# A change to a kernel

A Trainium2 kernel in raw Bass. Each change is traced through the code before it is run; then its result is given, and at the end why.

## The inputs

From the reference program:

~~~python
D_MODEL = 1024
BATCH = 1
SEQ = 512
DEPTH = 1
DEC_BATCH = 1
DEC_SEQ = 1024
PAST_LEN = 128
HEAD_DIM = 64
N_HEADS = D_MODEL // HEAD_DIM
A_HEADS = N_HEADS // 2
A_KV_HEADS = 2
A_GROUP = A_HEADS // A_KV_HEADS
A_RADIUS = 128
B_HEADS = N_HEADS - A_HEADS
B_DILATIONS = ((128, 1), (512, 4), (2048, 16))
A_WIDTH = A_HEADS * HEAD_DIM
A_KV_WIDTH = A_KV_HEADS * HEAD_DIM
B_WIDTH = B_HEADS * HEAD_DIM
MIX_WIDTH = A_WIDTH + B_WIDTH
IN_WIDTH = A_WIDTH + 2 * A_KV_WIDTH + 3 * B_WIDTH
N_EXPERTS = 16
N_GROUPS = 4
EXPERTS_PER_GROUP = N_EXPERTS // N_GROUPS
TOP_K = 2
D_EXPERT = 256
D_SHARED = 256
DEEPNORM_ALPHA = (2 * DEPTH) ** 0.25
DEEPNORM_BETA = (8 * DEPTH) ** -0.25
LN_EPS = 1e-5
RMS_EPS = 1e-6
kernel_name = "hybrid_bidir_window_dilated_moe_encoder"
_drawn_inputs = setup_inputs
def setup_inputs(seed: int = 0) -> dict:
    key = jax.random.key(seed)
    ks = jax.random.split(key, 22)
    nrm = jax.random.normal
    f32 = jnp.float32
    col_scale = jnp.concatenate([
        jnp.ones((A_WIDTH + A_KV_WIDTH,), f32),
        jnp.full((A_KV_WIDTH,), DEEPNORM_BETA, f32),
        jnp.ones((2 * B_WIDTH,), f32),
        jnp.full((B_WIDTH,), DEEPNORM_BETA, f32)])
    return {
        "x_prompt": nrm(ks[0], (BATCH, SEQ, D_MODEL), f32),
        "x_sample": nrm(ks[1], (DEC_BATCH, DEC_SEQ, D_MODEL), f32),
        "w_in": nrm(ks[2], (DEPTH, D_MODEL, IN_WIDTH), f32) * D_MODEL ** -0.5 * col_scale,
        "sink_a": nrm(ks[3], (DEPTH, A_HEADS), f32),
        "norm_a": 1.0 + 0.02 * nrm(ks[4], (DEPTH, A_WIDTH), f32),
        "norm_b": 1.0 + 0.02 * nrm(ks[5], (DEPTH, B_WIDTH), f32),
        "w_out": nrm(ks[6], (DEPTH, MIX_WIDTH, D_MODEL), f32) * MIX_WIDTH ** -0.5 * DEEPNORM_BETA,
        "ln1_g": 1.0 + 0.02 * nrm(ks[7], (DEPTH, D_MODEL), f32),
        "ln1_b": 0.02 * nrm(ks[8], (DEPTH, D_MODEL), f32),
        "w_router": nrm(ks[9], (D_MODEL, N_EXPERTS), f32) * D_MODEL ** -0.5,
        "router_bias": 0.01 * nrm(ks[10], (N_EXPERTS,), f32),
        "w_gate": nrm(ks[11], (DEPTH, N_EXPERTS, D_MODEL, D_EXPERT), f32) * D_MODEL ** -0.5,
        "w_up": nrm(ks[12], (DEPTH, N_EXPERTS, D_MODEL, D_EXPERT), f32) * D_MODEL ** -0.5,
        "w_down": nrm(ks[13], (DEPTH, N_EXPERTS, D_EXPERT, D_MODEL), f32) * D_EXPERT ** -0.5 * DEEPNORM_BETA,
        "ws_gate": nrm(ks[14], (DEPTH, D_MODEL, D_SHARED), f32) * D_MODEL ** -0.5,
        "ws_up": nrm(ks[15], (DEPTH, D_MODEL, D_SHARED), f32) * D_MODEL ** -0.5,
        "ws_down": nrm(ks[16], (DEPTH, D_SHARED, D_MODEL), f32) * D_SHARED ** -0.5 * DEEPNORM_BETA,
        "ln2_g": 1.0 + 0.02 * nrm(ks[17], (DEPTH, D_MODEL), f32),
        "ln2_b": 0.02 * nrm(ks[18], (DEPTH, D_MODEL), f32),
    }
def setup_inputs(seed=0):
    import zlib
    import numpy as np
    out = dict(_drawn_inputs(seed))
    spreads = {}
    factors = {}
    for name, (base, spread) in spreads.items():
        noise = np.random.default_rng([zlib.crc32(name.encode()), seed]).standard_normal(out[name].shape)
        drawn = base * np.exp(spread * noise) if base else spread * noise
        out[name] = __import__('jax').numpy.asarray(drawn.astype(out[name].dtype))
    for name, factor in factors.items():
        out[name] = (out[name] * factor).astype(out[name].dtype)
    return out
~~~

## The kernel

This version passes the check below. Parts that the changes do not touch are left out, as marked.

~~~python
import numpy as np
import concourse.bass as bass
from concourse import mybir
from contextlib import ExitStack
FP32 = mybir.dt.float32
FP32R = mybir.dt.float32r
I32 = mybir.dt.int32
U32 = mybir.dt.uint32
ALU = mybir.AluOpType
ACT = mybir.ActivationFunctionType
AX = mybir.AxisListType
P = 128
D = 1024
KD = D // P
SEQS = ((0, 512), (512, 1024))
TOKENS = 1536
TILES = TOKENS // P
# ... lines 18 to 20 left out
NE = 16
# ... lines 22 to 28 left out
ST = 256
EARLY = 3
LATE = TOKENS // ST - EARLY
SLOT_TILES = (2 * TOKENS + NE * (ST - 1)) // ST // 2 * 2 + 2
# ... lines 33 to 40 left out
GROUPS = 9
LAST_GROUPS = 6
# ... lines 43 to 48 stand in the diff
    slopes = np.exp2(-8.0 * h / 16).astype(np.float32)
    p = np.arange(P)[:, None]
    hd8 = np.float32(8.0)
    def table(step, ok, slope, mult=None):
        t = -slope * np.abs(step).astype(np.float32)
        if mult is not None:
# ... lines 55 to 74 left out
def encoder_layer(nc, x, w_in, sink, norm_a, norm_b, w_out, ln1_g, ln1_b, w_router, router_bias,
# ... lines 76 to 79 left out
    x1_d = nc.dram_tensor("x1_scratch", (TOKENS, D), FP32, kind="Internal").ap()
    y_d = nc.dram_tensor("y_scratch", (SLOT_TILES * ST, D), FP32, kind="Internal").ap()
    ctx = ExitStack()
    with ctx:
        def isb(name, *shape):
            return ctx.enter_context(nc.sbuf_tensor(name, list(shape), I32))
# ... lines 86 to 117 left out
        two_i = isb("two_i", P, TILES, 2)
# ... lines 119 to 124 left out
        def split_pair(stack, name, words):
            return [stack.enter_context(nc.sbuf_tensor(name + part, [P, words], FP32R))
                    for part in ("_hi", "_lo")]
        def whole(t, w):
            return t[:].rearrange("p (k c) -> p k c", c=w)
        def plain(a):
            return a.bitcast(FP32)
        RAW = 2 * D + KD * D
# ... lines 133 to 167 left out
        with ExitStack() as phase:
# ... lines 169 to 174 left out
            c_work = phase.enter_context(nc.sbuf_tensor("c_work", [P, 12288], FP32))
            take, _ = cut(c_work)
            x1s = take(2, D)
            res = take(D)
            x1T = take(KD, P)
            odt = take(2, 3 * PAIRS * 2 * OW)
            om = take(2, D)
            xr = take(2, D)
# ... lines 183 to 190 left out
            bst = take(2, 6)
            mv = take(2, 2)
# ... lines 193 to 198 stand in the diff
        hx = take(2, 512)
        raw_gu = take(KD, 2 * DE)
        raw_d = take(2, D)
        slab = take(2, D)
        base = take(TILES, D)
        with ExitStack() as phase:
            r_work = phase.enter_context(nc.sbuf_tensor("r_work", [P, 2 * GU], FP32))
# ... lines 206 to 222 left out
            ej = take(SLOT_TILES)
            rq = take(2, TILES * 2)
# ... lines 225 to 234 stand in the diff
        move(2048)
        ln2g = take(D)
        ln2b = take(D)
        zb = take(D)
        zjunk = take(D)
        ob = slab
        zsum, minus_mean, mean_32, zvar, rstd2 = (tri[:, TILES * c:TILES * c + TILES] for c in range(5))
        bank = [ctx.enter_context(nc.psum_tensor(f"bank{b}", [P, 512], FP32)) for b in range(8)]
        names = """c_loaded x_ld0 x_ld1 xt_made xts_ready
            v_made v_ready vb_st0 vb_st1 proj_made proj_hi proj_ready dup_done dup_q ta_loaded t1_loaded t2_loaded
            v1_loaded v2_loaded qk_made biased exp_done pT_made pT_ready pv_made o_ready units_begun steps_begun steps_late zeros_ready y_zeroed
            o_st0 o_st1 o_st2 wo_loaded wr_loaded
            wv_ld0 wv_ld1 wv_hi wv_made xs_hi wraw_ld wq_hi wq_lo wo_hi wo_lo
# ... lines 248 to 258 stand in the diff
        for g in range(3):
            s0, L = SEQS[g > 0]
# ... lines 261 to 305 left out
        PLAN = proj_plan([(0, 5), (6, 11), (12, 17), (18, 24), (25, 31), (33, 41), (42, 51), (52, 61), (62, 71)])
        PLAN_LAST = proj_plan([(0, 5), (6, 11), (12, 16), (17, 21), (22, 25), (27, 31)])
# ... lines 308 to 310 left out
        def splits(last):
            end = group_end(PLAN_LAST if last else PLAN)
            return {end[0] + 2: 0} if last else {end[0] + 2: 0, end[3] + 2: 1, end[5] + 2: 2}
# ... lines 314 to 324 left out
                return u, i, last
            return (u - UNITS, i + 1, False) if not last else None
# ... lines 327 to 332 stand in the diff
        def _(sp):
            x_t = x.rearrange("(t p) d -> t p d", p=P)
# ... lines 335 to 340 left out
            def wait(sem, value):
                sp.wait_ge(S[sem], value)
                sp.sem_inc(S["steps_begun"], 1)
# ... lines 344 to 387 left out
            def dup(n, what, g, slot, keys):
                wait("proj_ready", n + 1)
                cols = slice(GT * g, GT * g + GT)
                for half in range(2):
                    rows = slice(HD * half, HD * half + HD)
                    for part in range(2):
                        src = plain(stage[part][rows, :])
# ... lines 395 to 511 left out
            def load_raw_gu(gate_w, up_w):
                sp.dma_start(raw_gu[:, :, 0:DE], gate_w.rearrange("(k p) f -> p k f", p=P)).then_inc(S["wg_ld"], 16)
                sp.dma_start(raw_gu[:, :, DE:2 * DE], up_w.rearrange("(k p) f -> p k f", p=P))\
                  .then_inc(S["wg_ld"], 16)
            def load_raw_d(w):
                sp.dma_start(raw_d, w.rearrange("(k p) n -> p k n", p=P)).then_inc(S["wd_ld"], 16)
# ... lines 518 to 537 left out
                c_step(t, t % 2, lambda d, t=t: 0 <= t + d < TILES)
            x1_two = x1_d.rearrange("(q h p) d -> q p h d", h=2, p=P)
# ... lines 540 to 548 stand in the diff
            first = sp.value_load(ej_i[0:1, 0:1], min_val=0, max_val=NE - 1)
            load_raw_gu(w_gate[first], w_up[first])
            sp.wait_ge(S["table_ready"], 1)
            more = sp.value_load(more_i[0:1, 0:1], min_val=MIN_PAIRS - 2, max_val=SLOT_TILES // 2 - 2)
            def load_d(j):
                e = sp.value_load(ej_i[0:1, bass.ds(j, 1)], min_val=0, max_val=NE - 1)
                sp.wait_ge(S["wd_lo"], j * 4 + 4)
                load_raw_d(w_down[e])
            def load_gu(j):
                e = sp.value_load(ej_i[0:1, bass.ds(j, 1)], min_val=0, max_val=NE - 1)
                sp.wait_ge(S["wg_lo"], j * KD + KD)
# ... lines 560 to 563 left out
            wait("wg_lo", (more * 2 + 5) * KD)
            load_raw_gu(ws_gate, ws_up)
            def load_late(n):
                wait("xgT_made", (more * 2 + (EARLY + 4 + n)) * 2)
                if n > 0:
                    sp.wait_ge(S["base_set"], 2 * (EARLY + n))
                for h in range(2):
                    sp.dma_start(xg[:, h, :], x1_d[ST * (EARLY + n) + P * h:ST * (EARLY + n) + P * h + P, :])\
                      .then_inc(S["late_ld"], 16)
# ... lines 573 to 575 left out
            wait("wd_lo", more * 8 + 20)
# ... lines 577 to 579 left out
            wait("wg_lo", (more * 2 + 6) * KD)
            sp.dma_start(ln2g, ln2_g.partition_broadcast(P)).then_inc(S["ln2_loaded"], 16)
            sp.dma_start(ln2b, ln2_b.partition_broadcast(P)).then_inc(S["ln2_loaded"], 16)
            out_st = (S["out_st0"], S["out_st1"])
            for t in range(TILES):
                sp.wait_ge(S["fin_ready"], t + 1)
# ... lines 586 to 589 left out
        def _(pe):
            def transposes(src, banks, sem):
                for c in range(KD):
                    last = nc.tensor.transpose(banks[c // 4][:, P * (c % 4):P * (c % 4) + P],
                                               src[:, P * c:P * c + P], ident)
                last.then_inc(sem, 1)
# ... lines 596 to 637 left out
            KEYS = {0: (3, 0), 24: (4, 2), 40: (6, 2)}
            QUERIES = {0: (1, 5), 8: (2, 5), 16: (3, 5), 24: (4, 5), 40: (5, 5), 56: (6, 5)}
            def qk(u, i, last):
                kind, half, q_hi, q_lo, k, n, tab, v = kinds[u]
                if u in KEYS:
                    first, per = KEYS[u]
                    pe.wait_ge(S["dup_done"], 64 * (first + (i * 3 if u else 0)))
                if u in QUERIES:
                    first, per = QUERIES[u]
                    pe.wait_ge(S["dup_q"], 128 * (first + i * 6))
# ... lines 648 to 652 left out
            def pT(u, i, last):
# ... lines 654 to 656 left out
                for c in sorted(range(len(v)), key=lambda c: -v[c][0]):
                    r = v[c][0]
                    end = nc.tensor.transpose(bank[2 + u % 2][0:r, P * c:P * c + P],
                                              prob[:, ring(u, last), at[c]:at[c] + r], ident)
                end.then_inc(S["pT_made"], 1)
            def pv(u, i):
# ... lines 663 to 669 left out
                for c, (r, rows) in enumerate(v):
                    end = nc.tensor.matmul(o, probT[0:r, u % 2, P * c:P * c + P], rows,
                                           start=c == 0, stop=c == len(v) - 1)
                if u % 4 == 3:
                    end.then_inc(S["pv_made"], 1)
# ... lines 675 to 682 left out
            def pair(i, last):
                for g in range(UNITS):
                    for u in ahead(g, last):
                        if (at := unit_at(u, i, last)) is not None:
                            qk(*at)
                    proj_steps(g, i, last)
                    if (at := unit_at(g + 1, i, last)) is not None:
# ... lines 690 to 700 left out
            def dxt(src, half, q, n):
                if n >= LATE0:
# ... lines 703 to 710 stand in the diff
                    pe.wait_ge(S["oT_lo"], TILES)
                if n == EARLY and half == 0:
                    pe.wait_ge(S["table_ready"], 1)
                transposes(src[:, half, :], bank[5:7] if n == 0 else bank[2:4], S["xgT_made"])
            def op(t, s, first=False, between=None):
                pe.wait_ge(S["oT_lo"], t + 1)
                if first:
# ... lines 718 to 721 left out
                if between is not None:
                    order.sort(key=lambda kc: kc[1])
                for k, c in order:
                    if between is not None and (k, c) == (0, 1):
                        between()
                    a, b = s * D + k * P, k * D + 512 * c
                    last = three(bank[c][:], oT_hi[:, a:a + P], oT_lo[:, a:a + P],
                                 wo_hi[:, b:b + 512], wo_lo[:, b:b + 512], k == 0, k == KD - 1)
                last.then_inc(S["op_made"], 1)
# ... lines 731 to 748 left out
            def c_step(t, s, ok, n):
# ... lines 750 to 756 left out
                if n == TILES - 2:
                    dxt(slab, 0, 0, 0)
# ... lines 759 to 768 left out
            def dgu(q, s, n, after=None):
                pe.wait_ge(S["xg_lo"], 2 * q + 2)
# ... lines 771 to 782 stand in the diff
                                     x_hi[:, k, :], x_lo[:, k, :], k == 0, k == KD - 1)
                    if f == 3:
                        last.then_inc(S["gx_made"], 1)
                    if after is not None:
                        after(f)
            def ddn(q, s, half, n):
                if half == 0:
                    pe.wait_ge(S["h_lo"], q + 1)
                    if n == 0 or EARLY <= n <= LATE0:
                        pe.wait_ge(S["wd_lo"], 4 if n == 0 else (q - (EARLY - 2)) * 4)
                if n > 0:
                    pe.wait_ge(S["y_read0" if half == 0 else "y_read1"], q)
                else:
                    pe.wait_ge(S["lg_ready"], TILES)
                for k in range(2):
                    for c in range(2):
                        a, b = s * 512 + k * 256 + half * P, k * D + 512 * c
                        last = three(bank[4 + 2 * half + c][:], h_hi[:, a:a + P], h_lo[:, a:a + P],
                                     wd_hi[:, b:b + 512], wd_lo[:, b:b + 512], k == 0, k == 1)
# ... lines 802 to 816 stand in the diff
                    ddn(q - 1, 1 - s, 0, n - 1)
                if not last:
                    dxt(src, 1, q + 1, n + 1)
                if down:
                    ddn(q - 1, 1 - s, 1, n - 1)
            pe.wait_ge(S["xg_lo"], 2)
            x1t(TILES - 2, 0, banks=bank[5:7])
# ... lines 824 to 827 left out
            pe.wait_ge(S["xg_lo"], 2 * EARLY)
# ... lines 829 to 835 left out
                                        start=False, stop=t == TILES - 1)
# ... lines 837 to 849 stand in the diff
            dxt(xg, 1, EARLY, EARLY)
# ... lines 851 to 857 left out
            for n in range(LATE):
                d_step(more * 2 + (EARLY + 4 + n), (n + 1) % 2, LATE0 + n)
            end = more * 2 + (EARLY + 4 + LATE - 1)
            for half in range(2):
                ddn(end, LATE % 2, half, LATE0 + LATE - 1)
        @block.scalar
        def _(act):
            def copy(o, i):
                return nc.scalar.activation(o, i, ACT.Copy)
            def two_banks(dst, banks, sem):
                copy(dst[:, 0:4, :], banks[0][:].rearrange("p (k c) -> p k c", c=P))
                copy(dst[:, 4:8, :], banks[1][:].rearrange("p (k c) -> p k c", c=P)).then_inc(sem, 1)
            vb_st = (S["vb_st0"], S["vb_st1"])
            for n, c in (("vb_st0", 16), ("vb_st1", 16), ("o_st0", 16), ("o_st1", 16), ("o_st2", 16),
                         ("y_st0", 16), ("y_st1", 16)):
                act.sem_inc(S[n], c)
# ... lines 874 to 916 left out
            STAGE_FREE = [("dup_q", 2), ("dup_q", 3), ("dup_done", 5), ("dup_q", 4), ("dup_done", 6),
                          ("dup_q", 5), ("dup_q", 6), ("dup_done", 7)]
            def stage_free(n, i):
                what, first = STAGE_FREE[n]
                if what == "dup_q":
                    act.wait_ge(S["dup_q"], 128 * (i * 6 + first))
                else:
                    act.wait_ge(S["dup_done"], 64 * (i * 3 + first))
# ... lines 925 to 941 left out
            def pair(i, last):
                end = group_end(PLAN_LAST if last else PLAN)
# ... lines 944 to 994 left out
            def high(dst, at, step, banks, sem):
                view = dst[:].rearrange("p (k c) -> p k c", c=step)[:, at // step:at // step + KD,
                                                                  at % step:at % step + P]
                copy(view[:, 0:4, :], banks[0][:].rearrange("p (k c) -> p k c", c=P))
                copy(view[:, 4:8, :], banks[1][:].rearrange("p (k c) -> p k c", c=P)).then_inc(sem, 1)
            def oT_high(t, s):
                act.wait_ge(S["oT_made"], t + 1)
                high(oT_hi, s * D, P, bank[5:7], S["oT_hi"])
# ... lines 1003 to 1005 left out
            def x1t(t, banks=bank[2:4]):
                act.wait_ge(S["x1T_made"], t + 1)
                two_banks(x1T, banks, S["x1T_ready"])
# ... lines 1009 to 1017 stand in the diff
                    norm(2, 0)
# ... lines 1019 to 1024 left out
                if ok(-3):
                    x1t(t - 3)
# ... lines 1027 to 1033 stand in the diff
                nc.scalar.activation(w[0][:, bass.ds(k * 512, 512)], raw_gu.rearrange("p k f -> p (k f)")
                                     [:, bass.ds(k * 512, 512)], ACT.Copy).then_inc(S["wg_hi"], 1)
# ... lines 1036 to 1045 left out
            act.wait_ge(S["wg_ld"], 32)
# ... lines 1047 to 1057 left out
            def gu_split(q, s, n):
                act.wait_ge(S["wg_ld"], (q - (EARLY - 2)) * 32)
# ... lines 1060 to 1062 left out
                act.wait_ge(S["gx_made"], q - 1)
                for k in range(KD):
                    gu_high(0, k, w_gu[gu_slot(s, n)])
            def dn_split(q, n):
                if n == 0:
                    act.wait_ge(S["wd_ld"], 16)
                    act.wait_ge(S["op_made"], TILES)
                else:
                    act.wait_ge(S["wd_ld"], (q - (EARLY - 2)) * 16)
                    act.wait_ge(S["dx_made"], 2 * q)
                flat = raw_d.rearrange("p k n -> p (k n)")
                for c in range(4):
                    copy(wd_hi[:, 512 * c:512 * c + 512], flat[:, 512 * c:512 * c + 512]).then_inc(S["wd_hi"], 1)
            def y_rows(q, half):
                act.wait_ge(S["dx_made"], 2 * q + half + 1)
                if half == 0:
                    act.wait_ge(S["gcol_ready"], q - (EARLY - 1))
                act.wait_ge(S["y_st0" if half == 0 else "y_st1"], (q - (EARLY - 1)) * 16)
                for c in range(2):
                    last = nc.scalar.activation(slab[:, half, 512 * c:512 * c + 512], bank[4 + 2 * half + c][:],
                                                ACT.Copy, scale=gcol[:, half:half + 1])
                last.then_inc(S["y_read0" if half == 0 else "y_read1"], 1)
                act.wait_ge(S["y_read0" if half == 0 else "y_read1"], q + 1)
                act.dma_start(y_t[2 * q + (half - 2 * EARLY)], slab[:, half, :])\
                   .then_inc(S["y_st0" if half == 0 else "y_st1"], 16)
            def base_set(tile, rows):
                for h in range(2):
                    nc.scalar.activation(base[:, 2 * tile + h, :], rows[:, h, :], ACT.Copy, scale=ALPHA)\
# ... lines 1091 to 1098 stand in the diff
                    gu_split(q + 1, 1 - s, n + 1)
                if n == 0:
                    dn_split(0, 0)
                    lg(TILES - 2)
                    x1t(TILES - 1, banks=bank[5:7])
# ... lines 1104 to 1115 stand in the diff
                    nc.scalar.activation(score.rearrange("p t e -> p (t e)"), logits.rearrange("p t e -> p (t e)"),
                                         ACT.Exp, scale=-1.0).then_inc(S["lgexp_done"], 1)
                if last:
                    act.wait_ge(S["wg_lo"], (q - (EARLY - 2)) * KD - (LATE - 1) * KD)
                    act.sem_inc(S["steps_late"], 1)
                    for t in range(2):
# ... lines 1122 to 1141 stand in the diff
                nc.scalar.activation(minus_mean[:, c], zsum[:, c], ACT.Copy, scale=-1.0 / D)
                nc.scalar.activation(mean_32[:, c], zsum[:, c], ACT.Copy, scale=-1.0 / D / 32)
# ... lines 1144 to 1150 stand in the diff
            x1t(TILES - 2, banks=bank[5:7])
            store_x1(TILES - 1, 1)
# ... lines 1153 to 1159 left out
            for n in range(LATE):
                d_step(more * 2 + (EARLY + 4 + n), (n + 1) % 2, LATE0 + n)
# ... lines 1162 to 1164 left out
        def _(dve):
# ... lines 1166 to 1171 left out
            def xt(t):
                dve.wait_ge(S["xs_hi"], t + 1)
                for c in range(2):
                    hi, lo = (whole(w, TOKENS)[:, 4 * c:4 * c + 4, t * P:t * P + P] for w in (xT_hi, xT_lo))
# ... lines 1176 to 1202 left out
            def bias(u, i, last):
# ... lines 1204 to 1210 left out
                dve.sem_inc(S["units_begun"], 1)
# ... lines 1212 to 1231 left out
            def pair(i, last):
                end = group_end(PLAN_LAST if last else PLAN)
# ... lines 1234 to 1263 left out
            def low(dst, hi, at, step, banks, sem):
                dv, hv = (a[:].rearrange("p (k c) -> p k c", c=step)[:, at // step:at // step + KD,
                                                                   at % step:at % step + P]
                          for a in (dst, hi))
                for c in range(2):
                    last = V.tensor_tensor(dv[:, 4 * c:4 * c + 4, :],
                                           banks[c][:].rearrange("p (k c) -> p k c", c=P),
                                           plain(hv[:, 4 * c:4 * c + 4, :]), ALU.subtract)
                last.then_inc(sem, 1)
# ... lines 1273 to 1275 left out
            def residual(t, s, n):
                dve.drain()
                dve.wait_ge(S["op_made"], t + 1)
# ... lines 1279 to 1309 left out
            def merge_factors(t, s):
# ... lines 1311 to 1313 left out
                V.tensor_tensor(mR[:, 0, :], mL[:, 0, :], mD[:, 3, :], ALU.add)
                V.tensor_tensor(mR[:, 1, :], mL[:, 1, :], mL[:, 2, :], ALU.add)
# ... lines 1316 to 1321 left out
            def merge_rows(t, s):
# ... lines 1323 to 1326 left out
                                mW[:, 2, :].unsqueeze(2).to_broadcast([P, 8, HD]), ALU.mult)
                V.tensor_tensor(om[:, s, 0:512].rearrange("p (h e) -> p h e", e=HD), heads(s)[:, 0, :, 0:HD],
# ... lines 1329 to 1337 stand in the diff
                if ok(2):
                    merge_max(t + 2, s, m * 16 + 32)
# ... lines 1340 to 1342 left out
                    merge_factors(t + 2, s)
                    merge_rows(t + 2, s)
# ... lines 1345 to 1351 stand in the diff
            bias(0, 0, False)
            bias(1, 0, False)
# ... lines 1354 to 1365 left out
            def gu_split(q, s, n):
                flat = raw_gu.rearrange("p k f -> p (k f)")
                w_hi, w_lo = w_gu[gu_slot(s, n)]
                for k in range(KD):
                    w = slice(512 * k, 512 * k + 512)
                    dve.wait_ge(S["wg_hi"], (q - (EARLY - 1)) * KD + (k + 1))
                    V.tensor_tensor(w_lo[:, w], flat[:, w], plain(w_hi[:, w]), ALU.subtract)\
                     .then_inc(S["wg_lo"], 1)
            def dn_split(q, n):
                flat = raw_d.rearrange("p k n -> p (k n)")
                for c in range(4):
                    w = slice(512 * c, 512 * c + 512)
                    dve.wait_ge(S["wd_hi"], c + 1 if n == 0 else (q - (EARLY - 1)) * 4 + (c + 1))
                    V.tensor_tensor(wd_lo[:, w], flat[:, w], plain(wd_hi[:, w]), ALU.subtract)\
                     .then_inc(S["wd_lo"], 1)
# ... lines 1381 to 1386 stand in the diff
                last.then_inc(S["y_read0" if half == 0 else "y_read1"], 1)
            def gated(q, s):
                dve.wait_ge(S["sg_ready"], q + 1)
                V.tensor_tensor(hx[:, s, :], sg[:, s, :], bank[1][:], ALU.mult).then_inc(S["hx_made"], 1)
            def h_low(q, s):
# ... lines 1392 to 1417 stand in the diff
                n = val.shape[1] * val.shape[2] // 4
                v4, c4, r4_ = (a.rearrange("p t e -> p (t e)").rearrange("p (n f) -> p n f", f=4)
                               for a in (val, tmp, rk))
                V.tensor_copy(r4_, start.unsqueeze(1).to_broadcast([P, n, 4]))
                for d in range(1, 4):
# ... lines 1423 to 1425 left out
                    V.tensor_tensor(r4_[:, :, d:4], r4_[:, :, d:4], c4[:, :, 0:4 - d], ALU.add)
# ... lines 1427 to 1431 left out
            def route_scores():
                V.memset(msk[:, TILES, :], 0.0)
                dve.wait_ge(S["lgexp_done"], 1)
                V.tensor_scalar(flat(score), flat(score), 1.0, None, ALU.add)
# ... lines 1436 to 1516 left out
            def route_done():
                dve.wait_ge(S["idm_made"], 1)
                V.tensor_copy(gtab, bank[2][:, COLS:2 * COLS])
                V.tensor_copy(idtab[:], bank[2][:, 0:COLS]).then_inc(S["table_ready"], 1)
            out_st = (S["out_st0"], S["out_st1"])
            def z_out(t, s):
                if t == 0:
                    dve.wait_ge(S["ln2_loaded"], 32)
                dve.wait_ge(S["z_rstd"], t + 1)
                if t > 1:
                    dve.wait_ge(out_st[s], t // 2 * 16)
                dve.drain()
                V.scalar_tensor_tensor(zb, base[:, t, :], minus_mean[:, t:t + 1], ln2g, ALU.add, ALU.mult)
# ... lines 1530 to 1550 stand in the diff
            add_shared(0, 0, 1)
# ... lines 1552 to 1562 stand in the diff
            with dve.Fori(0, more) as i:
                d_step(2 * i + (EARLY + 3), 0, EARLY + 3)
                d_step(2 * i + (EARLY + 4), 1, EARLY + 4)
# ... lines 1566 to 1578 stand in the diff
            G = nc.gpsimd
            def rsqrt(dst, src, eps):
                G.tensor_tensor(dst, src, eps.to_broadcast([P, dst.shape[1]]), ALU.add)
                pool.drain()
                return G.tensor_tensor(dst, dst, minus_half.to_broadcast([P, dst.shape[1]]), ALU.pow)
            def c_step(t, s, ok, k=None):
# ... lines 1585 to 1590 left out
                if k is not None:
                    pool.wait_ge(S["wg_hi"], k + 1)
                    w = bass.ds(k * 512, 512)
                    G.tensor_tensor(gu1[1][:, w], raw_gu.rearrange("p k f -> p (k f)")[:, w],
                                    plain(gu1[0][:, w]), ALU.subtract).then_inc(S["wg_lo"], 1)
# ... lines 1596 to 1603 left out
            for h in range(2):
# ... lines 1605 to 1610 stand in the diff
                for h in range(2):
                    G.indirect_dma_start(out=xg[:, h, :], out_offset=None, in_=x1_d,
                                         in_offset=bass.IndirectOffsetOnAxis(ap=idc[:, h:h + 1].bitcast(U32),
                                                                             axis=0)).then_inc(S["g_ld"], 16)
            def weights(q):
# ... lines 1616 to 1622 stand in the diff
                gather(i + (EARLY + 2), None)
            end = more * 2 + (EARLY + 3)
            weights(end - 1)
            weights(end)
# ... lines 1627 to 1655 stand in the diff
def kernel(**inputs):
# ... lines 1657 to 1670 left out
    args.append(nc.dram_tensor("out_y", (TOKENS, D), FP32, kind="ExternalOutput").ap())
# ... lines 1672 to 1675 left out
~~~

## The check

Each version is built for the chip and then run in the instruction-level simulator with its race detector on. The run must end, and the outputs must be finite and agree with the reference within bounds. A version can fail by a data race, a semaphore race, a deadlock, NaN or inf, wrong values, a read of memory that it has not written, or a refusal by the build. The simulator fills memory that was never written with NaN and refuses most reads of bytes that still belong to an earlier tile.

## Change 1, to the kernel above

~~~diff
--- before.py
+++ after.py
@@ -43,6 +43,7 @@
 WO_UNIT = 44
 ZERO_PARTS = 16
 MERGE_UNIT = 62
+ROWS = 4
 BIG = 3.0e38
 def constants():
     h = np.arange(1, 17, dtype=np.float32)
@@ -193,6 +194,9 @@
             rstd = take(2, 1)
             oT_hi, oT_lo = split_pair(phase, "oT", 2 * D)
         GU = KD * 2 * DE
+        with ExitStack() as phase:
+            phase.enter_context(nc.sbuf_tensor("xg2_space", [P, RAW + 8 * D], FP32))
+            xg2 = split_pair(phase, "xgT2", KD * 2 * P)
         d_work = ctx.enter_context(nc.sbuf_tensor("d_work", [P, RAW + TILES * D], FP32))
         take, _ = cut(d_work)
         sg = take(2, 512)
@@ -225,10 +229,14 @@
             oneB = take(2 * TILES, 2, COLS)
             oneA = take(2 * TILES, P)
         gu0 = split_pair(ctx, "w_gu0", GU)
-        xg_hi, xg_lo = split_pair(ctx, "xgT", KD * 2 * P)
+        xg1 = split_pair(ctx, "xgT", KD * 2 * P)
         wd_hi, wd_lo = split_pair(ctx, "w_dn", 2 * D)
         h_hi, h_lo = split_pair(ctx, "hT", 2 * 512)
         xg = ctx.enter_context(nc.sbuf_tensor("xg", [P, 2, D], FP32))
+        with ExitStack() as phase:
+            xg3 = split_pair(phase, "xgT3", KD * 2 * P)
+            rbuf_t = phase.enter_context(nc.sbuf_tensor("rbuf", [P, ROWS * D], FP32))
+            rbuf = rbuf_t[:].rearrange("p (b d) -> p b d", d=D)
         gu1 = split_pair(ctx, "w_gu1", GU)
         w_gu = (gu0, gu1)
         take, move = cut(d_work)
@@ -248,11 +256,11 @@
             od_ld0 od_ld1 xr_ld0 xr_ld1 x1_st0 x1_st1 op_made res_done oT_made oT_hi oT_lo om_ready
             merge_need merge_exp merged squares rms_rstd ln_var ln_rstd x1_ready x1T_made x1T_ready
             lg_made lg_ready lgexp_done
-            rows_ld base_set wg_ld wd_ld wg_hi wg_lo wd_hi wd_lo xgT_made xg_hi xg_lo gx_made sg_ready
+            rows_ld rows1_ld base_set wg_ld wd_ld wg_hi wg_lo wd_hi wd_lo xgT_made xg_hi xg_lo gx_made sg_ready
             hx_made h_hi h_lo dx_made y_read0 y_read1 y_st0 y_st1
             cum_need cum_made cum_read ej_ready id_need idm_made table_ready ids_col gathers_begun g_ld late_ld
-            gcol_ready ln2_loaded z_var z_eps z_rstd fin_ready out_st0 out_st1""".split()
-        names += [f"e_add{t}" for t in range(TILES)]
+            gcol_ready ln2_loaded z_added z_var z_eps z_rstd fin_ready out_st0 out_st1""".split()
+        names += [f"e_add{t}" for t in range(TILES)] + [f"r_ld{b}" for b in range(ROWS)]
         S = {n: ctx.enter_context(nc.semaphore(n)) for n in names}
         block = ctx.enter_context(nc.Block())
         kinds = []
@@ -327,6 +335,8 @@
         LATE0 = EARLY + 6
         def gu_slot(s, n):
             return 1 if n < EARLY else 0 if n >= LATE0 else 1 - s
+        def xg_of(n):
+            return xg2 if n in (1, EARLY + 1) else xg3 if n == LATE0 + 1 else xg1
         FIRST_BANK = [7, 6, 7, 6, 7, 6]
         PROJ_BANK = [7, 6, 7, 6, 7, 7, 6, 7, 6]
         @block.sync
@@ -540,9 +550,13 @@
             for q in range(EARLY):
                 for h in range(2):
                     sp.wait_ge(S[f"x1_st{h}"], 16 * (q + 1))
-                if q > 0:
-                    sp.wait_ge(S["base_set"], 2 * q)
-                    sp.wait_ge(S["xgT_made"], 2 * q)
+                if q == 1:
+                    sp.wait_ge(S["op_made"], TILES)
+                    sp.dma_start(xg[:], x1_two[q]).then_inc(S["rows1_ld"], 16)
+                    continue
+                if q > 1:
+                    sp.wait_ge(S["base_set"], 2)
+                    sp.wait_ge(S["xgT_made"], 2)
                 sp.dma_start(slab, x1_two[q]).then_inc(S["rows_ld"], 16)
             sp.wait_ge(S["ej_ready"], 1)
             sp.wait_ge(S["wg_lo"], KD)
@@ -703,8 +717,14 @@
                     pe.wait_ge(S["late_ld"], 32 * (n - LATE0 + 1))
                 elif n >= EARLY:
                     pe.wait_ge(S["g_ld"], (q - (EARLY - 1)) * 32)
+                elif n == 1:
+                    pe.wait_ge(S["rows1_ld"], 16)
                 else:
-                    pe.wait_ge(S["rows_ld"], 16 * (q + 1))
+                    pe.wait_ge(S["rows_ld"], 16 * (n // 2 + 1))
+                if n == EARLY and half:
+                    pe.wait_ge(S["hx_made"], EARLY)
+                    transposes(src[:, half, :], bank[0:2], S["xgT_made"])
+                    return
                 if n > 0 or half:
                     pe.wait_ge(S["xg_lo"], 2 * q + half)
                 else:
@@ -771,12 +791,14 @@
                 if n == 0 or EARLY <= n <= LATE0:
                     pe.wait_ge(S["wg_lo"], KD if n == 0 else (q - (EARLY - 2)) * KD)
                 if n > 0:
-                    pe.wait_ge(S["hx_made"], q)
+                    pe.wait_ge(S["sg_ready"], q)
                 else:
                     pe.wait_ge(S["res_done"], TILES)
                 w_hi, w_lo = (whole(w, 2 * DE) for w in w_gu[gu_slot(s, n)])
-                x_hi, x_lo = whole(xg_hi, 2 * P), whole(xg_lo, 2 * P)
+                x_hi, x_lo = (whole(w, 2 * P) for w in xg_of(n))
                 for f in range(4):
+                    if f == 2 and n > 0:
+                        pe.wait_ge(S["hx_made"], q)
                     o = bank[f // 2][:, 256 * (f % 2):256 * (f % 2) + 256]
                     for k in range(KD):
                         last = three(o, w_hi[:, k, P * f:P * f + P], w_lo[:, k, P * f:P * f + P],
@@ -802,15 +824,29 @@
                 last.then_inc(S["dx_made"], 1)
             def d_step(q, s, n):
                 last = n == LATE0 + LATE - 1
-                src = slab if n + 1 < EARLY else xg
+                src = slab if n + 1 < EARLY and n + 1 != 1 else xg
                 down = n > 0 and n != EARLY
-                def logits_first(f):
+                def first(f):
                     if f == 0:
                         rt(TILES - 2)
                         x1t(TILES - 1, 1, banks=bank[5:7])
+                    if f == 1:
+                        dxt(src, 0, q + 1, n + 1)
                     if f == 2:
                         rt(TILES - 1)
-                dgu(q, s, n, logits_first if n == 0 else None)
+                        dxt(src, 1, q + 1, n + 1)
+                def first_routed(f):
+                    if f in (1, 2):
+                        dxt(src, f - 1, q + 1, n + 1)
+                def first_late(f):
+                    if f == 1:
+                        for half in range(2):
+                            ddn(q - 1, 1 - s, half, n - 1)
+                            dxt(src, half, q + 1, n + 1)
+                among = {0: first, EARLY: first_routed, LATE0: first_late}.get(n)
+                dgu(q, s, n, among)
+                if among is not None:
+                    return
                 if not last:
                     dxt(src, 0, q + 1, n + 1)
                 if down:
@@ -837,13 +873,13 @@
             last.then_inc(S["cum_made"], 1)
             dgu(2, 0, 2)
             ddn(1, 1, 0, 1)
-            ddn(1, 1, 1, 1)
             pe.wait_ge(S["id_need"], 1)
             for c in range(2 * TILES):
                 last = nc.tensor.matmul(bank[2][:, 0:2 * COLS], oneA[:, c, :],
                                         oneB[:, c].rearrange("p a b -> p (a b)"),
                                         start=c == 0, stop=c == 2 * TILES - 1)
             last.then_inc(S["idm_made"], 1)
+            ddn(1, 1, 1, 1)
             ddn(2, 0, 0, 2)
             ddn(2, 0, 1, 2)
             dxt(xg, 0, EARLY, EARLY)
@@ -1009,9 +1045,9 @@
             def store_x1(t, s):
                 act.wait_ge(S["x1_ready"], t + 1)
                 act.dma_start(x1_t[t], x1s[:, s, :]).then_inc(S["x1_st1" if s else "x1_st0"], 16)
-            def xg_high(q, half, banks=bank[2:4]):
+            def xg_high(q, half, n, banks=bank[2:4]):
                 act.wait_ge(S["xgT_made"], 2 * q + half + 1)
-                high(xg_hi, half * P, 2 * P, banks, S["xg_hi"])
+                high(xg_of(n)[0], half * P, 2 * P, banks, S["xg_hi"])
             def c_step(t, s, ok, n=4):
                 if n == 0:
                     merge_exp(2)
@@ -1027,7 +1063,7 @@
                 if ok(2) and n > 0:
                     norm(t + 2, s)
                 if n == TILES - 1:
-                    xg_high(0, 0, bank[5:7])
+                    xg_high(0, 0, 0, bank[5:7])
                 if ok(-1) and ok(0):
                     store_x1(t - 1, 1 - s)
             def gu_high(n_k, k, w):
@@ -1091,8 +1127,12 @@
                       .then_inc(S["base_set"], 1)
             def d_step(q, s, n):
                 last = n == LATE0 + LATE - 1
-                if EARLY <= n - 2 < LATE0:
+                soon = n in (0, EARLY, LATE0)
+                if EARLY <= n - 2 < LATE0 - 1:
                     y_rows(q - 2, 1)
+                if n == LATE0:
+                    act.wait_ge(S["late_ld"], 32)
+                    base_set(EARLY, xg)
                 if EARLY <= n - 1 <= LATE0:
                     dn_split(q - 1, n - 1)
                 if EARLY < n + 1 <= LATE0:
@@ -1104,12 +1144,23 @@
                 if n == 1:
                     for h in range(2):
                         act.wait_ge(S[f"x1_st{h}"], 16 * (TILES // 2))
-                if n < EARLY:
-                    act.wait_ge(S["rows_ld"], 16 * (q + 1))
+                if n == 1:
+                    act.wait_ge(S["rows1_ld"], 16)
+                    base_set(n, xg)
+                elif n < EARLY:
+                    act.wait_ge(S["rows_ld"], 16 * (n // 2 + 1))
                     base_set(n, slab)
-                if n >= LATE0:
+                if n > LATE0:
                     act.wait_ge(S["late_ld"], 32 * (n - LATE0 + 1))
                     base_set(EARLY + n - LATE0, xg)
+                if n == LATE0:
+                    y_rows(q - 1, 0)
+                if soon:
+                    xg_high(q + 1, 0, n + 1)
+                if n == LATE0:
+                    y_rows(q - 1, 1)
+                if soon:
+                    xg_high(q + 1, 1, n + 1)
                 if n == 0:
                     lg(TILES - 1)
                     act.wait_ge(S["lg_ready"], TILES)
@@ -1122,20 +1173,21 @@
                         z_stats(t)
                 act.wait_ge(S["gx_made"], q + 1)
                 nc.scalar.activation(sg[:, s, :], bank[0][:], ACT.Silu).then_inc(S["sg_ready"], 1)
-                if not last and n != EARLY - 1:
-                    xg_high(q + 1, 0)
+                if not last and not soon and n != EARLY - 1:
+                    xg_high(q + 1, 0, n + 1)
                 act.wait_ge(S["hx_made"], q + 1)
                 copy(h_hi[:, s * 512:s * 512 + 512], hx[:, s, :]).then_inc(S["h_hi"], 1)
                 if n == EARLY - 1:
                     gu_split(q + 1, 1 - s, n + 1)
-                    xg_high(q + 1, 0)
-                if not last:
-                    xg_high(q + 1, 1)
-                if EARLY <= n - 1 < LATE0:
+                    xg_high(q + 1, 0, n + 1)
+                    xg_high(q + 1, 1, n + 1, bank[0:2])
+                elif not last and not soon:
+                    xg_high(q + 1, 1, n + 1)
+                if EARLY <= n - 1 < LATE0 - 1:
                     y_rows(q - 1, 0)
             def z_stats(t):
                 c = slice(t, t + 1)
-                act.wait_ge(S[f"e_add{t}"], 32)
+                act.wait_ge(S["z_added"], t + 1)
                 act.drain()
                 nc.scalar.activation(zjunk, base[:, t, :], ACT.Copy, accum_out=zsum[:, c])
                 act.drain()
@@ -1144,7 +1196,7 @@
                 act.drain()
                 nc.scalar.activation(zjunk, base[:, t, :], ACT.Square, scale=1.0 / 32,
                                      bias=mean_32[:, c], accum_out=zvar[:, c]).then_inc(S["z_var"], 1)
-            xg_high(0, 1, bank[5:7])
+            xg_high(0, 1, 0, bank[5:7])
             lg(TILES - 4)
             x1t(TILES - 3)
             lg(TILES - 3)
@@ -1329,9 +1381,10 @@
                                 mW[:, 0, :].unsqueeze(2).to_broadcast([P, 8, HD]), ALU.mult)
                 dve.drain()
                 V.tensor_tensor(om[:, s, 512:1024], om[:, s, 512:1024], junk2, ALU.add).then_inc(S["merged"], 1)
-            def xg_low(q, half, banks=bank[2:4]):
+            def xg_low(q, half, n, banks=bank[2:4]):
                 dve.wait_ge(S["xg_hi"], 2 * q + half + 1)
-                low(xg_lo, xg_hi, half * P, 2 * P, banks, S["xg_lo"])
+                hi, lo = xg_of(n)
+                low(lo, hi, half * P, 2 * P, banks, S["xg_lo"])
             def c_step(t, s, m, ok, n=4):
                 if ok(-1):
                     residual(t - 1, 1 - s, (m + s) * 16)
@@ -1345,7 +1398,7 @@
                 if ok(1) and n == 0:
                     oT_low(t + 1, 1 - s)
                 if n == TILES - 1:
-                    xg_low(0, 0, bank[5:7])
+                    xg_low(0, 0, 0, bank[5:7])
                 if ok(-1):
                     ln1_stats(t - 1, 1 - s)
                     ln1_apply(t - 1, 1 - s, None if isinstance(t, int) and t < 3 else (m + s - 1) * 16)
@@ -1381,6 +1434,8 @@
             def add_shared(q, tile, half):
                 dve.wait_ge(S["dx_made"], 2 * q + half + 1)
                 dve.wait_ge(S["base_set"], 2 * tile + half + 1)
+                if tile >= EARLY:
+                    dve.wait_ge(S[f"e_add{2 * tile + half}"], 16)
                 for c in range(2):
                     b = base[:, 2 * tile + half, 512 * c:512 * c + 512]
                     last = V.tensor_tensor(b, b, bank[4 + 2 * half + c][:], ALU.add)
@@ -1392,26 +1447,37 @@
                 dve.wait_ge(S["h_hi"], q + 1)
                 V.tensor_tensor(h_lo[:, s * 512:s * 512 + 512], hx[:, s, :],
                                 plain(h_hi[:, s * 512:s * 512 + 512]), ALU.subtract).then_inc(S["h_lo"], 1)
+            def add_rows(t):
+                dve.wait_ge(S[f"r_ld{t % ROWS}"], 16 * (t // ROWS) + 16)
+                dve.wait_ge(S[f"e_add{t}"], 16)
+                dve.drain()
+                V.tensor_tensor(base[:, t, :], base[:, t, :], rbuf[:, t % ROWS, :], ALU.add).then_inc(S["z_added"], 1)
             def d_step(q, s, n):
                 last = n == LATE0 + LATE - 1
+                soon = n in (0, EARLY, LATE0)
                 if n > LATE0 + 1:
                     add_shared(q - 2, EARLY + n - 2 - LATE0, 1)
                 if EARLY <= n - 1 <= LATE0:
                     dn_split(q - 1, n - 1)
                 if EARLY < n + 1 <= LATE0:
                     gu_split(q + 1, 1 - s, n + 1)
+                if n == LATE0 + 1:
+                    add_rows(0)
+                    add_rows(1)
                 if last:
+                    add_rows(2)
                     z_out(0, 0)
+                    add_rows(3)
                     z_out(1, 1)
+                if soon:
+                    xg_low(q + 1, 0, n + 1)
+                    xg_low(q + 1, 1, n + 1)
                 gated(q, s)
-                if not last:
-                    xg_low(q + 1, 0)
+                if not last and not soon:
+                    xg_low(q + 1, 0, n + 1)
                 h_low(q, s)
-                if not last:
-                    xg_low(q + 1, 1)
-                if n == EARLY:
-                    add_shared(q - 1, n - 1, 0)
-                    add_shared(q - 1, n - 1, 1)
+                if not last and not soon:
+                    xg_low(q + 1, 1, n + 1)
                 if n > LATE0:
                     add_shared(q - 1, EARLY + n - 1 - LATE0, 0)
             def ranks(val, tmp, rk, start):
@@ -1530,21 +1596,21 @@
                 dve.drain()
                 V.scalar_tensor_tensor(ob[:, s, :], zb, rstd2[:, t:t + 1], ln2b, ALU.mult, ALU.add)\
                  .then_inc(S["fin_ready"], 1)
-            xg_low(0, 1, bank[5:7])
+            xg_low(0, 1, 0, bank[5:7])
             residual(TILES - 1, 1, 16 * (TILES // 2))
             ln1_stats(TILES - 1, 1)
             ln1_apply(TILES - 1, 1, 16 * (TILES // 2 - 1))
             dn_split(0, 0)
+            xg_low(1, 0, 1)
+            xg_low(1, 1, 1)
             gated(0, 0)
-            xg_low(1, 0)
             h_low(0, 0)
-            xg_low(1, 1)
             route_scores()
             route_groups()
             gated(1, 1)
-            xg_low(2, 0)
+            xg_low(2, 0, 2)
             h_low(1, 1)
-            xg_low(2, 1)
+            xg_low(2, 1, 2)
             add_shared(0, 0, 0)
             route_slots()
             route_tables()
@@ -1552,11 +1618,13 @@
             gated(2, 0)
             h_low(2, 0)
             add_shared(1, 1, 0)
+            route_done()
             add_shared(1, 1, 1)
-            route_done()
             gu_split(EARLY, 1, EARLY)
-            xg_low(EARLY, 0)
-            xg_low(EARLY, 1)
+            add_shared(2, 2, 0)
+            add_shared(2, 2, 1)
+            xg_low(EARLY, 0, EARLY)
+            xg_low(EARLY, 1, EARLY, bank[0:2])
             for q in range(EARLY, EARLY + 3):
                 d_step(q, q % 2, q)
             more = dve.value_load(more_i[0:1, 0:1], min_val=MIN_PAIRS - 2, max_val=SLOT_TILES // 2 - 2)
@@ -1566,13 +1634,16 @@
             d_step(more * 2 + (EARLY + 3), 0, EARLY + 5)
             for n in range(LATE):
                 d_step(more * 2 + (EARLY + 4 + n), (n + 1) % 2, LATE0 + n)
-            z_out(2, 0)
-            z_out(3, 1)
             end = more * 2 + (EARLY + 4 + LATE - 1)
             add_shared(end - 1, EARLY + LATE - 2, 1)
+            for t in range(2, 4):
+                add_rows(t + 2)
+                z_out(t, t % 2)
             for half in range(2):
                 add_shared(end, EARLY + LATE - 1, half)
             for t in range(4, TILES):
+                if t + 2 < TILES:
+                    add_rows(t + 2)
                 z_out(t, t % 2)
         @block.gpsimd
         def _(pool):
@@ -1605,6 +1676,8 @@
                 pool.wait_ge(S[f"x1_st{h}"], 16 * (TILES // 2))
             def gather(q, s):
                 pool.wait_ge(S["xgT_made"], q * 2)
+                if s == 0:
+                    pool.wait_ge(S["base_set"], 4)
                 G.tensor_copy(idc[:], idtab[:, bass.ds((q - EARLY) * 2, 2)]).then_inc(S["ids_col"], 1)
                 pool.wait_ge(S["ids_col"], q - (EARLY - 1))
                 pool.sem_inc(S["gathers_begun"], 1)
@@ -1616,7 +1689,7 @@
                 pool.wait_ge(S["y_read1"], q)
                 G.tensor_copy(gcol, gtab[:, bass.ds((q - EARLY) * 2, 2)]).then_inc(S["gcol_ready"], 1)
             gather(EARLY, 0)
-            gather(EARLY + 1, 1)
+            gather(EARLY + 1, None)
             more = pool.value_load(more_i[0:1, 0:1], min_val=MIN_PAIRS - 2, max_val=SLOT_TILES // 2 - 2)
             with pool.Fori(0, more * 2 + 2) as i:
                 weights(i + EARLY)
@@ -1627,29 +1700,40 @@
             for half in range(2):
                 pool.wait_ge(S["y_st0" if half == 0 else "y_st1"], more * 32 + 80)
                 pool.sem_inc(S["gathers_begun"], 1)
-            def add_rows(t, c):
-                if c:
-                    pool.wait_ge(S[f"e_add{t}"], 16)
-                elif t >= 2 * EARLY:
-                    pool.wait_ge(S["y_read0" if t % 2 == 0 else "y_read1"], end + (t // 2 - EARLY + 2))
-                    pool.sem_inc(S["gathers_begun"], 1)
+            def first_rows(t):
+                if t >= 2 * EARLY:
+                    pool.wait_ge(S["base_set"], t + 1)
                 G.indirect_dma_start(out=base[:, t, :], out_offset=None, in_=y_d,
-                                     in_offset=bass.IndirectOffsetOnAxis(ap=two_i[:, t, c:c + 1].bitcast(U32),
-                                                                         axis=0),
+                                     in_offset=bass.IndirectOffsetOnAxis(ap=two_i[:, t, 0:1].bitcast(U32), axis=0),
                                      compute_op=ALU.add).then_inc(S[f"e_add{t}"], 16)
+            def second_rows(t):
+                if t >= ROWS:
+                    pool.wait_ge(S["z_added"], t - ROWS + 1)
+                G.indirect_dma_start(out=rbuf[:, t % ROWS, :], out_offset=None, in_=y_d,
+                                     in_offset=bass.IndirectOffsetOnAxis(ap=two_i[:, t, 1:2].bitcast(U32), axis=0))\
+                 .then_inc(S[f"r_ld{t % ROWS}"], 16)
             def z_rsqrt(t, s):
                 pool.wait_ge(S["z_var"], t + 1)
                 G.tensor_tensor(rstd2[:, t:t + 1], zvar[:, t:t + 1], eps_ln, ALU.add).then_inc(S["z_eps"], 1)
                 pool.wait_ge(S["z_eps"], t + 1)
                 G.tensor_tensor(rstd2[:, t:t + 1], rstd2[:, t:t + 1], minus_half, ALU.pow).then_inc(S["z_rstd"], 1)
-            LAG = 2
-            for t in range(TILES + 2 * LAG):
+            for t in (6, 7):
+                first_rows(t)
+            for t in range(3):
+                first_rows(t)
+                second_rows(t)
+            for t in (8, 9):
+                first_rows(t)
+            for t in range(3, 2 * EARLY):
+                first_rows(t)
+                second_rows(t)
+                z_rsqrt(t - 3, t % 2)
+            for t in (10, 11):
+                first_rows(t)
+            for t in range(2 * EARLY, TILES + 3):
                 if t < TILES:
-                    add_rows(t, 0)
-                if LAG <= t < TILES + LAG:
-                    add_rows(t - LAG, 1)
-                if t >= 2 * LAG:
-                    z_rsqrt(t - 2 * LAG, t % 2)
+                    second_rows(t)
+                z_rsqrt(t - 3, t % 2)
 _WEIGHTS = ["w_in", "sink_a", "norm_a", "norm_b", "w_out", "ln1_g", "ln1_b", "w_router", "router_bias",
             "w_gate", "w_up", "w_down", "ws_gate", "ws_up", "ws_down", "ln2_g", "ln2_b"]
 _WHOLE = {"w_router", "router_bias"}
~~~

### Trace

1. Hunks in diff order.
- `ROWS = 4`.
- `xg2`: a phase tensor pair behind `RAW + 8 * D` words, later covered by `d_work`.
- `xg1` renames the old pair. `xg3` and `rbuf` are phase tensors later covered by `gu1`.
- New semaphores `rows1_ld`, `z_added`, `r_ld0..3`; `xg_of(n)` picks a pair.
- SP: rows of q=1 go to `xg`, rows of q=0 and q=2 to `slab`.
- PE: new waits in `dxt`, EARLY half 1 into banks 0:2, `dgu` split waits, transposes inside `dgu` for n=0, EARLY, LATE0, and `ddn(1,1,1,1)` after `idm`.
- ACT: `xg_high` takes n; `base_set(EARLY)` and the last `y_rows` move; `z_stats` waits `z_added`.
- DVE: `xg_low` takes n; `add_shared` waits `e_add`; new `add_rows`; reordering.
- Pool: `gather` waits `base_set`; first rows accumulate by DMA, second rows land in `rbuf`.

2. Space and overlays. RAW is 10D. `d_work` holds sg D, hx D, raw_gu 4D, raw_d 2D, slab 2D, then base 12D, so 22D. `xg2` is 2 x 2048 words = 4D at offset 18D, which is `base[8..11]`. `xg3` (4D) plus `rbuf` (4D) equal `gu1` (8D). There is no growth. Both overlays need life-time checks.

3. `xg2` as base tiles 8 to 11. It is used for n=1 and n=EARLY+1=4. The first write to tiles 8, 9 is `base_set(4, xg)` at n=LATE0+1, and the Pool accumulate follows it. By then ACT has waited `gx_made` far past step 4. What lay at 18D in the C phase depends on omitted lines 169 to 174. The first write to `xg2` follows `xgT_made` 3, after every `op` on PE, after `res_done` TILES, and after `x1t(TILES-1)`. Weights, om and residual rows are finished there; `x1s` and `x1T` are taken first in `c_work`, whose start depends on those omitted lines too.

4. `xg` for q=1. SP waits `op_made` TILES before writing `xg`, the end of the C-phase region. Allocated last in that phase is `oT_hi/oT_lo` (4D), whose last reader is `op`. The overwriting gather of EARLY waits `xgT_made` 6 and `base_set` 4; ACT reaches 4 after `base_set(1, xg)`. Both readers are closed. For slab, q=2 waits `base_set` 2 and `xgT_made` 2. `rows_ld` counts 16 then 32, matching `16 * (n // 2 + 1)`.

5. Start of the D phase, a possible cycle. PE `dgu(0)`: f=0 does `rt(10)` and `x1t(11)`; f=1 does `dxt(xg,0,1,1)` with `rows1_ld` 16 and `xg_lo` 2; f=2 does `rt(11)`, then half 1 with `xg_lo` 3. ACT does `x1t(11)`, `base_set(0)`, `xg_high(1,0)`, `xg_high(1,1)`, then `lg(11)`. DVE does `dn_split`, `xg_low(1,0)`, `xg_low(1,1)`, `gated(0)`. Half 0 feeds `xg_lo` 3, which frees half 1. The order agrees on all three queues. Banks 2:3 held `x1T` of tile 9, which ACT copied before tile 10, whose readiness `rt(10)` needs.

6. `dgu` split wait. f=0,1 write bank 0, f=2,3 write bank 1. Bank 0 is read by Silu alone (`sg_ready` q); bank 1 by `gated` (`hx_made` q). Each bank has its own closing wait, and a new start flag clears only its own bank, as the Trainium skill's PSUM page describes the zero region.

7. Steps 1 to 3. `xg_high(2,..)` writes `xg1` while `dgu(1)` reads `xg2`; `dgu(0)` is done. `idm` now precedes `ddn(1,1,1,1)`; DVE runs `add_shared(1,1,0)`, `route_done`, `add_shared(1,1,1)`, the same order. Then `add_shared(2,..)` gives `y_read` 3, which `ddn(EARLY)` and `weights(3)` ask for. Transposes of EARLY half 1 enter banks 0:1 after `hx_made` 3, and `gated(2)` itself waited Silu. `dgu(3)` waits `xg_lo` 8, after DVE has read those banks.

8. Step EARLY (q=3). PE transposes q=4 at f=1 (`g_ld` 64, `xg_lo` 8) and f=2 (`xg_lo` 9). ACT first runs `gu_split(4)`, waiting `gx_made` 3, already met. DVE low parts precede `gated(3)`. In the dynamic loop every n maps to `xg1`, written after `gx_made` q+1. That is consistent in a middle trip.

9. Step LATE0, call it Q. Could `base_set` or `late_ld` lock? ACT: `y_rows(Q-2,1)`, `base_set(3)` with `late_ld` 32, `dn_split(Q-1)`, `y_rows(Q-1,0)`, `xg_high(Q+1,0)`, `y_rows(Q-1,1)`, `xg_high(Q+1,1)`. PE at f=1: ddn half 0, dxt half 0, ddn half 1, dxt half 1, interleaved identically. dxt needs `late_ld` 64; `load_late(1)` needs `base_set` 8, already given. SP lines 573 to 579 are omitted; its printed `wd_lo` wait (`more * 8 + 20`) is met by `dn_split(Q-1)` on DVE, ahead of `xg_low`. `gcol_ready` needs `y_read1` Q-1, given by the first entry. The removed later `y_rows` match the narrowed `LATE0 - 1` bounds, so every half is stored once.

10. `xg3` and `rbuf` over `gu1`. The last `gu1` step is EARLY+5 with s=0 (slot 1). LATE0 uses slot 0. `xg3` is written after transposes that follow that `dgu` on PE. `rbuf` is written after both `y_st` reach `more * 32 + 80`, meaning all `more*2+4` routed stores plus the initial 16; these follow the down product of EARLY+5.

11. Tail accumulation. `first_rows(6,7)` wait `base_set` 7, 8; (8,9) wait 9, 10; (10,11) wait 11, 12. ACT raises these at LATE0, LATE0+1, LATE0+2. `add_shared` on tiles 3 to 5 waits that row's `e_add` 16, so the DMA read-modify-write and DVE never overlap. For rows 0 to 5, the shared sums precede Pool through `y_read` and the `y_st` chain. `add_rows(t)` waits `r_ld` 16*(t//4)+16 and `e_add`, and drains before reading base. `second_rows(t)`, t>=4, waits `z_added` t-3, so each `rbuf` slot has been consumed and each `r_ld` has one DMA in flight.

12. Tail cycle check. Before the (8,9) wait, Pool issues second rows 0, 1, 2: enough for `add_rows(0..2)`. At the last step ACT needs `z_added` 1, 2 (given at LATE0+1). DVE `z_out(0)` needs `z_rsqrt(0)`, behind `second_rows(3)`, free. `z_out(1)` needs `z_rsqrt(1)` behind `second_rows(4)`, `z_added` 1. `z_out(2)` needs `z_rsqrt(2)`: `second_rows(5)` wants `z_added` 2, and `z_var` 3 wants `z_added` 3, done. `z_out(3)` needs `second_rows(6)`, `z_added` 3, and `z_var` 4 behind `add_rows(3)`. In the final loop, t=4: `add_rows(6)`, then `z_rsqrt(4)` behind `second_rows(7)` with `z_added` 4. The lead of two rows holds to t=11. Remaining `z_stats` lines (1162 to 1164) are omitted; the printed order permits them.

13. Legality. `rbuf` and base are SBUF, the gather destinations are single rows of D, and accumulation stays on GpSimd as the Trainium skill's DMA page requires. `add_rows` has two SBUF inputs, both from partition 0, so no quadrant mismatch.

14. Weighing. No fault was met. The riskiest new access is `xg2` inside base tiles 8 to 11 and old C-phase space, closed by `xgT_made` in `xg_high` and by the late `base_set`. Residual doubt lies in the omitted layout and SP lines. The forecast is a pass.

Verdict before the run: it passes the check (chance of passing: 80 in 100).

### Result

The version passed the check. It also gave the right result on a Trainium2 chip.

## Why change 1 passed

A near version failed with a data race:

~~~text
RaceCondition: Single-core race (core 0)
WRITE(xg) without proper synchronization with prior op READ(oT_lo) which is PE instruction #4102, but this WRITE is only synchronized with PE instructions through #4072. The current op is SDMA packets on HWDGE queue of SP (qSPDynamicHW) engines 0,1,2,3,4,5,6,7,8,9,10,11,12,13,14,15 (#447 on engine 0).
Prior Instruction I-4062 :  PE Matmult out=[dt.float32@bank1_set:[[512, 128], [1, 512]]] in=[dt.float32r@w_o_hi_set+512:[[8192, 128], [1, 512]], dt.float32r@oT_lo_set:[[2048, 128], [1, 128]]] start_tensor_calc=False stop_tensor_calc=False tile_size=(128, 128) tile_position=(0, 0) 
[cut]
~~~

From that version to this one:

~~~diff
--- before.py
+++ after.py
@@ -552,4 +552,5 @@
                     sp.wait_ge(S[f"x1_st{h}"], 16 * (q + 1))
                 if q == 1:
+                    sp.wait_ge(S["op_made"], TILES)
                     sp.dma_start(xg[:], x1_two[q]).then_inc(S["rows1_ld"], 16)
                     continue
@@ -1188,4 +1189,5 @@
                 c = slice(t, t + 1)
                 act.wait_ge(S["z_added"], t + 1)
+                act.drain()
                 nc.scalar.activation(zjunk, base[:, t, :], ACT.Copy, accum_out=zsum[:, c])
                 act.drain()
~~~

The easiest place to break was SP's early load of rows 256 to 511: `sp.dma_start(xg[:], x1_two[q])` at q == 1. Before this change those rows went to `slab`; now they land in `xg`, which shares bytes with the C phase's `oT_lo`. The printed waits on `x1_st0` and `x1_st1` reach only 32 there, which does not show that the output projection is finished.

The line that holds is `sp.wait_ge(S["op_made"], TILES)`. `op` puts `last.then_inc(S["op_made"], 1)` on the last matmul for a tile, and the PSUM page says that matmuls complete in program order and that an increment attached to an engine instruction fires on completion. A count of 12 therefore follows every read of `oT_lo` by `op`.

The near version lacked that wait. Its message names the pair directly: WRITE(xg) against READ(oT_lo), PE instruction #4102, with the write ordered only through #4072. The prior instruction reads `w_o_hi` and `oT_lo` into bank1, as `op` does.

The rule, that a DMA may not overwrite bytes which an unordered matmul still reads, comes from the message; the line comes from the code. The near version on a chip was not run.

The trace in hindsight. The forecast was right. Step 4 decided it: it named `op_made`, `oT_hi/oT_lo` and `op` as last reader, though step 14 ranked `xg2` as riskier.

False: step 6, "Bank 0 is read by Silu alone"; `xg_high` and `xg_low` also read it through `bank[0:2]`. Step 7, "writes xg1 while dgu(1) reads xg2"; at n=1 ACT first waits `gx_made` q+1 = 2, so `dgu(1)` has finished. Step 12, "The lead of two rows holds to t=11"; `if t + 2 < TILES` adds the last row, 11, at t=9, so the lead is one at t=10 and none at t=11.

Steps 3, 9 and 12 leaned on left-out lines; the pass settles those doubts for the checked run.

To carry over. When a load is redirected into a buffer that overlays an earlier phase's tensor, find that tensor's last reader and check that the load is ordered after that reader's completion, as the wait on `op_made` orders it here.
